# A change to a kernel

A Trainium2 kernel in raw Bass. Each change is traced through the code before it is run; then its result is given, and at the end why.

## The inputs

From the reference program:

~~~python
D_MODEL = 2048
BATCH = 1
SEQ = 256
DEPTH = 2
DEC_BATCH = 8
DEC_SEQ = 4
PAST_LEN = 2048
PAGE_SIZE = 128
N_MIXERS = 2
N_A_LAYERS = (DEPTH + 1) // 2
N_B_LAYERS = DEPTH // 2
A_HEADS = 8
A_DK = D_MODEL // (2 * A_HEADS)
A_DV = D_MODEL // A_HEADS
A_CHUNK = 64
B_EXPAND = 2
B_DINNER = B_EXPAND * D_MODEL
B_HEADDIM = 64
B_HEADS = B_DINNER // B_HEADDIM
B_GROUPS = 8
B_DSTATE = 128
B_DCONV = 4
B_CONV_DIM = B_DINNER + 2 * B_GROUPS * B_DSTATE
B_CHUNK = 128
D_FF = 5632
FFN_CONV = 3
EPS = 1e-6
kernel_name = 'hybrid_mlstm_mamba2_convffn_step'
F32 = jnp.float32
_drawn_inputs = setup_inputs
def setup_inputs(seed: int = 0) -> dict:
    key = jax.random.key(seed)
    ks = iter(jax.random.split(key, 48))
    def nrm(shape, scale):
        return scale * jax.random.normal(next(ks), shape, F32)
    a_cols = 2 * A_HEADS * A_DK + 2 * A_HEADS * A_DV + 2 * A_HEADS
    b_cols = B_DINNER + B_CONV_DIM + B_HEADS
    i_bias = nrm((N_A_LAYERS, A_HEADS), 0.1)
    f_bias = jnp.linspace(3.0, 6.0, A_HEADS, dtype=F32)[None] + nrm((N_A_LAYERS, A_HEADS), 0.1)
    dt0 = jnp.exp(jax.random.uniform(next(ks), (N_B_LAYERS, B_HEADS), F32, math.log(1e-3), math.log(1e-1)))
    b_dt_bias = dt0 + jnp.log(-jnp.expm1(-dt0))
    b_A_log = jnp.log(jax.random.uniform(next(ks), (N_B_LAYERS, B_HEADS), F32, 1.0, 16.0))
    return {
        'x_prompt': nrm((BATCH, SEQ, D_MODEL), 1.0),
        'x_sample': nrm((DEC_BATCH, DEC_SEQ, D_MODEL), 1.0),
        'state_mlstm_C': nrm((N_A_LAYERS, DEC_BATCH, A_HEADS, A_DK, A_DV), 0.3),
        'state_mlstm_n': nrm((N_A_LAYERS, DEC_BATCH, A_HEADS, A_DK), 0.3),
        'state_mlstm_m': nrm((N_A_LAYERS, DEC_BATCH, A_HEADS), 1.0),
        'state_ssm': nrm((N_B_LAYERS, DEC_BATCH, B_HEADS, B_HEADDIM, B_DSTATE), 0.5),
        'state_ssm_conv': nrm((N_B_LAYERS, DEC_BATCH, B_DCONV - 1, B_CONV_DIM), 1.0),
        'state_ffn_conv': nrm((DEPTH, DEC_BATCH, FFN_CONV - 1, 2 * D_FF), 1.0),
        'norm_mix': 1.0 + nrm((DEPTH, D_MODEL), 0.05),
        'norm_ffn': 1.0 + nrm((DEPTH, D_MODEL), 0.05),
        'norm_final': 1.0 + nrm((D_MODEL,), 0.05),
        'a_w_in': nrm((N_A_LAYERS, D_MODEL, a_cols), D_MODEL ** -0.5),
        'a_b_if': jnp.concatenate([i_bias, f_bias], axis=-1),
        'a_w_out': nrm((N_A_LAYERS, A_HEADS * A_DV, D_MODEL), (A_HEADS * A_DV) ** -0.5),
        'b_w_in': nrm((N_B_LAYERS, D_MODEL, b_cols), D_MODEL ** -0.5),
        'b_conv_w': nrm((N_B_LAYERS, B_DCONV, B_CONV_DIM), B_DCONV ** -0.5),
        'b_conv_b': nrm((N_B_LAYERS, B_CONV_DIM), 0.02),
        'b_dt_bias': b_dt_bias,
        'b_A_log': b_A_log,
        'b_D': 1.0 + nrm((N_B_LAYERS, B_HEADS), 0.1),
        'b_norm_w': 1.0 + nrm((N_B_LAYERS, B_DINNER), 0.05),
        'b_w_out': nrm((N_B_LAYERS, B_DINNER, D_MODEL), B_DINNER ** -0.5),
        'f_w_up': nrm((DEPTH, D_MODEL, 2 * D_FF), D_MODEL ** -0.5),
        'f_conv_w': nrm((DEPTH, FFN_CONV, 2 * D_FF), FFN_CONV ** -0.5),
        'f_conv_b': nrm((DEPTH, 2 * D_FF), 0.02),
        'f_w_down': nrm((DEPTH, D_FF, D_MODEL), D_FF ** -0.5),
    }
def setup_inputs(seed=0):
    import zlib
    import numpy as np
    out = dict(_drawn_inputs(seed))
    spreads = {}
    factors = {'f_conv_b': 3.875}
    for name, (base, spread) in spreads.items():
        noise = np.random.default_rng([zlib.crc32(name.encode()), seed]).standard_normal(out[name].shape)
        drawn = base * np.exp(spread * noise) if base else spread * noise
        out[name] = __import__('jax').numpy.asarray(drawn.astype(out[name].dtype))
    for name, factor in factors.items():
        out[name] = (out[name] * factor).astype(out[name].dtype)
    return out
~~~

## The kernel

This version passes the check below. Parts that the changes do not touch are left out, as marked.

~~~python
from contextlib import ExitStack
import numpy as np
import concourse.bass as bass
from concourse import mybir
F32 = mybir.dt.float32
F32R = mybir.dt.float32r
ACT = mybir.ActivationFunctionType
ALU = mybir.AluOpType
P = 128
D_MODEL = 2048
KT = D_MODEL // P
TP, NB, SL = 256, 8, 4
TS = NB * SL
T = TP + TS
A_HEADS, A_DK, A_DV = 8, 128, 256
B_HEADS, B_GROUPS = 64, 8
B_DINNER = 4096
D_FF = 5632
FT = D_FF // P
# ... lines 20 to 26 left out
SC = TP + P + TS
# ... lines 28 to 58 left out
class Count:
    def __init__(self, base, *terms):
        self.base, self.terms = base, terms
    def plus(self, n):
        return Count(self.base + n, *self.terms)
    def times(self, n):
        return Count(self.base * n, *[(r, s * n) for r, s in self.terms])
# ... lines 66 to 72 left out
    def value(self):
# ... lines 74 to 77 left out
def wait(eng, sem, count):
    if isinstance(count, int):
        count = Count(count)
    if count.base <= 0:
        return
    eng.wait_ge(sem, count.value)
# ... lines 84 to 89 left out
class Own:
    def __init__(self, eng, sem):
        self.eng, self.sem, self.n = eng, sem, 0
# ... lines 93 to 95 left out
    def sync(self):
        wait(self.eng, self.sem, self.n)
    def link(self, ins):
        self.mark(ins)
        self.sync()
def trunk(nc, d, o):
    with ExitStack() as ctx:
        def sb(name, shape, dt=F32, stack=ctx):
            return stack.enter_context(nc.sbuf_tensor(name, shape, dt))
        def sem(name):
            return ctx.enter_context(nc.semaphore(name))
# ... lines 107 to 114 left out
        future = sb("future", [P, SC])
        seg_keep = sb("seg_keep", [64, T])
        in_batch = sb("in_batch", [P, NB])
        head_ident = sb("head_ident", [P, 64])
        fold = sb("fold", [P, TS])
# ... lines 120 to 166 left out
        BP = 3 + TP + NB * (3 + SL)
        with ExitStack() as st:
# ... lines 169 to 172 left out
            b_s = sb("b_s", [P, NB, P], F32, st)
            b_sp = sb("b_sp", [P, P], F32, st)
            b_old = sb("b_old", [P, 6, NB * 3], F32, st)
# ... lines 176 to 190 stand in the diff
            b_x3 = sb("b_x3", [3 * TS, P], F32R, st)
            b_b3 = sb("b_b3", [3 * TS, P], F32R, st)
            b_bm = sb("b_bm", [3 * TS, NB, P], F32R, st)
# ... lines 194 to 196 left out
        a_qm = a_rows[:, 0, :].rearrange("p (b x) -> p b x", x=TS + SL)
        a_qm_of = [a_rows[:, 0, TS * b:TS * (b + 1)] for b in range(NB)]
        a_ys = a_rows[:, 1, 0:A_DV]
        a_nq = a_sum[:, P:P + TS]
# ... lines 201 to 209 stand in the diff
        raw_landed = [sem("raw_landed0"), sem("raw_landed1")]
        w_high, w_low, front_done, chunk_done, proj_taken, res_added = map(sem, (
            "w_high", "w_low", "front_done", "chunk_done", "proj_taken", "res_added"))
        consts_in, norm_w_in, y_weighted, y_ready, y_stored = map(sem, (
            "consts_in", "norm_w_in", "y_weighted", "y_ready", "y_stored"))
        x_in = [sem(f"x_in{n}") for n in range(len(X_PARTS))]
        ag_high, ag_low, front2_in, mid_in = map(sem, ("ag_high", "ag_low", "front2_in", "mid_in"))
        warm_ready = sem("warm_ready")
        act_own, dve_own, pool_own, pool_passed, pe_passed = map(sem, (
            "act_own", "dve_own", "pool_own", "pool_passed", "pe_passed"))
        squared, sq_added, mean_ready, eps_ready, root_ready = map(sem, (
            "squared", "sq_added", "mean_ready", "eps_ready", "root_ready"))
        hn_hi_ready, hn_lo_ready, rstd_ready, part_high, part_low, late_in = map(sem, (
            "hn_hi_ready", "hn_lo_ready", "rstd_ready", "part_high", "part_low", "late_in"))
        part_in = [[sem(f"part_in{c}_{n}") for n in range(3)] for c in range(2)]
        a_n_in, ga_exp, ga_onep, ga_ln, ga_logs, ga_rows, ga_turned, ga_done = map(sem, (
            "a_n_in", "ga_exp", "ga_onep", "ga_ln", "ga_logs", "ga_rows", "ga_turned", "ga_done"))
        a_sel_ready, a_scores, a_kv0, a_dlog, a_dexp, a_kv0_tok, a_probs, a_v1, a_v1_tok, a_vmask = map(sem, (
            "a_sel_ready", "a_scores", "a_kv0", "a_dlog", "a_dexp", "a_kv0_tok", "a_probs", "a_v1", "a_v1_tok",
            "a_vmask"))
        a_num, a_htmp, a_hhi, a_hlo, a_cupd, a_cadd, a_cp_ready = map(sem, (
            "a_num", "a_htmp", "a_hhi", "a_hlo", "a_cupd", "a_cadd", "a_cp_ready"))
        a_c_in, a_c_out = [sem("a_c_in0"), sem("a_c_in1")], [sem("a_c_out0"), sem("a_c_out1")]
        a_summed, a_padded = sem("a_summed"), sem("a_padded")
        a_cp_out, a_nm_out, a_steps, a_otanh, a_klow, a_yraw, a_ysr, ga_high, ga_low = map(sem, (
            "a_cp_out", "a_nm_out", "a_steps", "a_otanh", "a_klow", "a_yraw", "a_ysr", "ga_high", "ga_low"))
# ... lines 236 to 248 stand in the diff
        b_yst, b_decayed, b_sadd, b_spr, b_yg, b_gsq, b_gms, b_groot, b_gn, b_ghi, b_glo = map(sem, (
            "b_yst", "b_decayed", "b_sadd", "b_spr", "b_yg", "b_gsq", "b_gms", "b_groot", "b_gn", "b_ghi",
            "b_glo"))
        b_s_in, b_sT_in, b_s_out, b_sp_out, b_steps, b_xhigh, b_xlow, b_blow = map(sem, (
            "b_s_in", "b_sT_in", "b_s_out", "b_sp_out", "b_steps", "b_xhigh", "b_xlow", "b_blow"))
        def in_bank(c):
            return M1 + c.base - 4 if c.base in (4, 5) else c.base % 4
# ... lines 256 to 272 left out
        def _(sp):
            def load(c, src, cols):
                wait(sp, w_low, c.plus(-1).times(2))
                sp.dma_start(w_raw[:, c.base % 2, 0:cols], src).then_inc(raw_landed[c.base % 2], 16)
            sp.dma_start(norm_w[:], d["norm_w"]).then_inc(norm_w_in, 16)
            def load_part(c, src, n):
                cols = slice(n * PART, (n + 1) * PART)
                landed = part_in[c][n] if n < 3 else raw_landed[c]
                sp.dma_start(w_raw[:, c, cols], src[:, cols]).then_inc(landed, 16)
# ... lines 282 to 349 left out
        def _(pe):
            def gemm(c, bank, hi, lo, tiles, first=True, last=True, each=None, at=0, done=True, whole=True):
# ... lines 352 to 354 left out
                for k, t in enumerate(tiles):
# ... lines 356 to 359 left out
                    col = slice((at + k) * P, (at + k + 1) * P)
# ... lines 361 to 368 left out
            def mm(out, lhs, rhs, start=True, stop=True):
                return nc.tensor.matmul(out, lhs, rhs, start=start, stop=stop, skip_group_check=True)
# ... lines 371 to 391 left out
            for t in range(KT):
# ... lines 393 to 395 left out
                col, first, last = slice(t * P, (t + 1) * P), t == 0, t == KT - 1
# ... lines 397 to 541 left out
            def gate_columns_b():
                pe.wait_ge(gb_rows, 1)
# ... lines 544 to 551 left out
                mm(ps[:, M3, :], mean_mat[0:64, :], b_spread).then_inc(gb_turned, 1)
            def b_mix(u, p, j):
                bT, cT = b_io[:, p, 0, :], b_io[:, p, 1, :]
                if j == 0:
# ... lines 556 to 558 left out
                    wait(pe, b_sadd, u.times(8))
                    wait(pe, b_spr, u.times(4))
                    score_blocks(M0, bT, cT)
                    turn_blocks(M1, bT)
                    for k in range(4):
                        turn(ps[:, M2, k * P:(k + 1) * P], b_io[:, p, 2 + k, 0:P])
                        m = turn(ps[:, M3, k * P:(k + 1) * P], b_io[:, p, 2 + k, P:TP])
                    m.then_inc(b_cbx, 1)
                if j in (1, 3, 5, 7):
                    k = (j - 1) // 2
                    if j == 1:
                        wait(pe, b_xt_out, u.plus(1))
# ... lines 571 to 582 stand in the diff
                    for b in range(NB):
                        g = b % 4
                        m = mm(ps[TS * g:TS * (g + 1), M3, P:2 * P], b_cm_of[b], b_sT[:, b, :], b < 4, b >= 4)
                    m.then_inc(b_yraw, 1)
                if j in (2, 4, 6, 8):
                    k = (j - 2) // 2
                    wait(pe, b_wts, u.times(4).plus(k + 1))
                    wait(pe, b_xs_out, u.plus(1))
                    wait(pe, b_yg, u.times(4).plus(k))
                    wait(pe, b_ysr, u.times(4).plus(k + 1))
                    halves = [(slice(64 * e, 64 * (e + 1)), slice(k * P + 64 * e, k * P + 64 * (e + 1))) for e in range(2)]
                    for e, (rows, hc) in enumerate(halves):
                        mm(ps[rows, M2, 0:TP], b_xdt[:, 0, hc], b_dec[:, e, 0:TP], True, False)
                    for e, (rows, hc) in enumerate(halves):
# ... lines 597 to 606 stand in the diff
                    mm(ps[:, M3, 0:P], b_xw[:, 1, :], b_bt[:, 1, :], False, True).then_inc(b_yst, 1)
                if j == 9:
                    wait(pe, b_gsum, u.plus(1).times(2))
                    wait(pe, b_yg, u.plus(1).times(4))
                    mm(ps[:, M2, 0:T], mean_mat[:], b_io[:, p, 2, :], True, False)
                    wait(pe, b_gsq, u.plus(1).times(4))
                    mm(ps[:, M2, 0:T], mean_mat[:], b_io[:, p, 5, :], False, True).then_inc(b_gms, 1)
            def b_group(u, p, c, mixed, outs=None):
                for j in range(10):
                    if outs is not None:
# ... lines 617 to 620 left out
                        if with_out(p, j):
                            place = OUT_SLOTS[p].index(j)
                            first, second = b_place(u.base - 3 - u.base % 2), b_place(u.base - 2 - u.base % 2)
                            tiles = [*range(first, first + 4), *range(second, second + 4)]
# ... lines 625 to 629 left out
                    else:
                        wait(pe, proj_taken, u.times(10).plus(EA_BIN + j - 3))
                        gemm(c.plus(j), (N_BIN + 10 * p + j) % 4, hn_hi, hn_lo, range(KT))
# ... lines 633 to 639 stand in the diff
            b_out = b_out_hi, b_out_lo
            b_group(Count(0), 0, Count(C_BIN), None)
            b_group(Count(1), 1, Count(C_BIN + 10), Count(0))
# ... lines 643 to 674 left out
            mm(ps[:, M0, 0:T], mean_mat[:], work[:, 1, :], False, True).then_inc(mean_ready, 1)
        @block.scalar
        def _(act):
            own = Own(act, act_own)
# ... lines 679 to 689 left out
            def norm(k):
                wait(act, mean_ready, k + 1)
                A(rstd[:], ps[:, M0, 0:T], ACT.Sqrt, bias=eps[:, 0:1]).then_inc(root_ready, 1)
            def input_high(k, t):
                A(hn_hi[:, t, :], x[:, t, :], ACT.Copy, scale=norm_w[:, k, t:t + 1] if isinstance(t, int)
                  else norm_w[:, k, bass.ds(t, 1)]).then_inc(hn_hi_ready, 1)
            def new_tile(buf, t, added, sq, k):
                wait(act, res_added, added)
                wait(act, sq_added, sq.plus(-1))
                A(work[:, buf, :], x[:, t.value, :], ACT.Square).then_inc(squared, 1)
                if k == 4:
                    at = t.value
                    w = norm_w[:, 4, at:at + 1] if isinstance(at, int) else norm_w[:, 4, bass.ds(at, 1)]
                    A(x[:, at, :], x[:, at, :], ACT.Copy, scale=w).then_inc(y_weighted, 1)
                elif k is not None:
                    input_high(k, t.value)
            def down(c0, tiles_done, sq0, last=False, k=None):
                def pair(i, tail):
# ... lines 708 to 864 left out
            def ffn(layer, c0, ea0, ed0, k):
                first = 2 * FT * layer
                def half(h):
                    last = layer == 1 and h == 1
                    def pair(i, par, first_pair=False):
                        m = Count(first // 2 + par).add(h, FH).add(i, 2)
                        for j in range(2):
# ... lines 872 to 877 left out
                            if j == 1:
# ... lines 879 to 882 left out
                                A(packed(th), f_samples(gate)[:, :, 0:SL], ACT.Tanh).then_inc(f_gated, 1)
                            wait(act, proj_taken, n.plus(ea0 + 1))
                            w = lambda tap: f_conv[:, layer, n.value, tap:tap + 1]
                            A(f_u[:, s, 0:FP - 2], f_pad[:, s, 0:FP - 2], ACT.Identity, bias=w(3),
                              scale=w(0)).then_inc(f_tap0, 1)
                        wait(act, f_prod, m.plus(1))
                        A(act_hi[:, Count(par).add(i, 2).value, :], f_act[:, par, :], ACT.Copy).then_inc(f_ahi, 1)
# ... lines 890 to 902 left out
            def gates_b(j):
                if j == 3:
                    wait(act, proj_taken, EA_BGATE + 1)
                    own.link(A(b_rows[0:64, 1, :], b_rows[0:64, 1, :], ACT.Identity, bias=b_small[:, 0:1]))
                    A(b_amp[:], b_small[:, 1:2], ACT.Exp)
                    own.link(A(b_tmp[:, 0, :], b_rows[0:64, 1, :], ACT.Abs))
                    A(b_rows[0:64, 2, :], b_tmp[:, 0, :], ACT.Exp, scale=-1.0).then_inc(gb_exp, 1)
                if j == 4:
                    act.wait_ge(gb_onep, 1)
# ... lines 912 to 918 stand in the diff
            def gate_columns_b():
                act.wait_ge(gb_turned, 1)
                for n, col in enumerate((b_nac, b_dtc, b_end)):
                    src = ps[:, M1 if n < 2 else M2, 192 * (n % 2):192 * (n % 2) + 192].rearrange(
# ... lines 923 to 929 stand in the diff
                    m = A(b_fade[rows, :, :], ps[rows, M3, :].rearrange("p (m e b) -> p e m b", e=2, b=NB)[:, e, :, :],
                          ACT.Copy, scale=float(D_MODEL))
                m.then_inc(gb_done, 1)
                act.wait_ge(gb_done, 1)
            def b_first_tap(u, p, slot):
# ... lines 935 to 937 left out
                if j < 6:
                    wait(act, b_silu, n)
                    w = lambda tap: b_conv[:, n.value, tap:tap + 1]
                    A(b_u[:, 0:BP - 3], b_pad[:, j % 2, 0:BP - 3], ACT.Identity, bias=w(4), scale=w(0)).then_inc(b_tap0, 1)
                else:
                    wait(act, b_silu, u.times(6).plus(sum(t < 6 for t in B_SLOTS[:slot])))
                    wait(act, b_zready, u.times(4).plus(j - 6))
                    A(b_th[:, 0:T], b_io[:, p, j, :], ACT.Tanh, scale=0.5).then_inc(b_ztanh, 1)
# ... lines 946 to 950 left out
                    A(b_th[:, 0:BP - 3], b_u[:, 0:BP - 3], ACT.Tanh).then_inc(b_tanh, 1)
            def samples_high(n):
                wait(act, b_xwr, n.plus(1))
# ... lines 954 to 966 stand in the diff
                    A(b_bt[0:TS, 2, :], ps[0:TS, M1, 2 * P:3 * P], ACT.Copy).then_inc(b_cbx_out, 1)
# ... lines 968 to 982 stand in the diff
                    k = (j - 3) // 2
                    n = u.times(4).plus(k)
                    wait(act, b_yst, n.times(2).plus(2))
# ... lines 986 to 991 left out
            def b_norm_root(u):
                wait(act, b_gms, u.plus(1))
                A(b_r[:], ps[:, M2, 0:T], ACT.Sqrt, bias=eps[:, 0:1]).then_inc(b_groot, 1)
# ... lines 995 to 1036 left out
        def _(dve):
            own = Own(dve, dve_own)
            V = nc.vector
            STT, TT, TS_ = V.scalar_tensor_tensor, V.tensor_tensor, V.tensor_scalar
            def low_part(c, cols):
                s = c.base % 2
                TT(w_lo[:, s, cols], w_raw[:, s, cols], w_hi[:, s, cols].bitcast(F32), ALU.subtract).then_inc(w_low, 1)
# ... lines 1044 to 1052 left out
            def norm(k, between=None):
# ... lines 1054 to 1056 left out
                V.reciprocal(rstd[:], rstd[:]).then_inc(rstd_ready, 1)
# ... lines 1058 to 1144 left out
            row = lambda n: a_rows[0:8, n, :]
# ... lines 1146 to 1306 left out
            def ffn(layer, c0, n0, ea0, k):
                first = 2 * FT * layer
# ... lines 1309 to 1317 left out
                for s in range(4):
                    V.memset(f_pad[:, s, 0:2], 0.0).then_inc(f_conved, 1)
                def half(h):
                    last = layer == 1 and h == 1
                    def pair(i, par, first_pair=False):
                        m = Count(first // 2 + par).add(h, FH).add(i, 2)
                        for j in range(2):
# ... lines 1325 to 1332 left out
                            wait(dve, f_prefix, n.plus(first + 1))
                            src = ps[:, (c0 + s) % 4, 0:T]
                            TT(f_pad[:, s, 2:2 + TP], src[:, 0:TP], rstd[:, 0:TP], ALU.mult)
                            TT(f_samples(f_pad[:, s, :])[:, :, 2:], packed(src), packed(rstd), ALU.mult).then_inc(proj_taken, 1)
# ... lines 1337 to 1345 left out
                            wait(dve, f_tap0, n.plus(first + 1))
# ... lines 1347 to 1349 left out
                            wait(dve, f_tap1, n.plus(first + 1))
# ... lines 1351 to 1355 left out
                        TT(packed(prod), packed(prod), f_samples(v)[:, :, 0:SL], ALU.mult).then_inc(f_prod, 1)
                        wait(dve, f_ahi, m.plus(1))
                        t = Count(par).add(i, 2).value
                        TT(act_lo[:, t, :], f_act[:, par, :], act_hi[:, t, :].bitcast(F32), ALU.subtract).then_inc(f_alo, 1)
                    if h == 0:
                        pair(0, 0, True)
                        pair(0, 1)
                    with dve.Fori(0, FH // 2 - (h == 0)) as i:
                        for par in range(2):
                            pair(i + 1 if h == 0 else i, par)
                    down(Count(c0 + 2 * FH).add(h, C_FHALF), n0 + 2 * FH, last, 2 if layer == 0 and h == 1 else None)
                half(0)
                half(1)
            ffn(0, C_F0, N_F0, EA_F0, 1)
            dve.wait_ge(f_new_out, 16)
# ... lines 1371 to 1376 stand in the diff
            split(Count(C_BGATE + 2))
            norm(2)
            TT(b_rows[0:64, 1, :], ps[0:64, (N_BIN - 1) % 4, 0:T], rstd[0:64, :], ALU.mult).then_inc(proj_taken, 1)
            brow = lambda n: b_rows[0:64, n, :] if n < 3 else b_tmp[:, n - 3, :]
            def gates_b(j):
                if j == 3:
                    dve.wait_ge(gb_exp, 1)
                    TS_(brow(3), brow(2), 1.0, None, ALU.add).then_inc(gb_onep, 1)
                    dve.wait_ge(gb_onep, 1)
                    own.link(TS_(brow(0), brow(3), -1.0, None, ALU.add))
                    own.link(TT(brow(0), brow(2), brow(0), ALU.subtract))
                    own.link(V.reciprocal(brow(2), brow(3)))
                    own.link(TT(brow(0), brow(0), brow(2), ALU.mult))
                if j == 4:
                    dve.wait_ge(gb_ln, 1)
                    own.link(TT(brow(4), brow(4), brow(0), ALU.add))
                    own.link(STT(brow(1), brow(1), 0.0, brow(4), ALU.max, ALU.add))
# ... lines 1394 to 1401 stand in the diff
                if j == 5:
                    own.link(TS_(b_rows[0:64, 2, 0:TP], b_rows[0:64, 0, 0:TP], -1.0, b_rows[0:64, 0, TP - 1:TP], ALU.mult, ALU.add))
                    end = packed(brow(0))[:, :, SL - 1:SL].to_broadcast([64, NB, SL])
                    TT(packed(brow(2)), end, packed(brow(0)), ALU.subtract).then_inc(gb_logs, 1)
            def b_take(u, p, done, bank, slot):
                wait(dve, chunk_done, done)
                src = ps[:, bank, 0:T]
                j = B_SLOTS[slot]
                if j < 6:
                    wait(dve, b_prefix, u.times(6).plus(j + 1))
                    TT(b_pad[:, j % 2, 3:3 + TP], src[:, 0:TP], rstd[:, 0:TP], ALU.mult)
                    TT(b_samples(b_pad[:, j % 2, :])[:, :, 3:], packed(src), packed(rstd), ALU.mult).then_inc(proj_taken, 1)
                else:
                    TT(b_io[:, p, j, :], src, rstd[:], ALU.mult).then_inc(proj_taken, 1)
            def b_post(u, p, slot):
                j = B_SLOTS[slot]
                n = u.times(6).plus(j)
                if j < 6:
# ... lines 1420 to 1423 left out
                    STT(out, pad[:, 1:BP - 2], w(1), out, ALU.mult, ALU.add).then_inc(b_taps, 1)
                    wait(dve, b_taps, n.times(2).plus(1))
                    STT(out, pad[:, 2:BP - 1], w(2), out, ALU.mult, ALU.add).then_inc(b_taps, 1)
                    wait(dve, b_taps, n.times(2).plus(2))
                    STT(out, pad[:, 3:BP], w(3), out, ALU.mult, ALU.add).then_inc(b_conved, 1)
                else:
                    wait(dve, b_ztanh, u.times(4).plus(j - 6 + 1))
                    STT(b_io[:, p, j, :], b_th[:, 0:T], 1.0, b_io[:, p, j, :], ALU.add, ALU.mult).then_inc(b_zready, 1)
# ... lines 1432 to 1445 left out
            def b_mix(u, p, j):
                uv = u.value
                if j == 1:
                    wait(dve, b_cbx, u.plus(1))
                    wait(dve, b_xwr, u.times(4))
                    wait(dve, b_yst, u.times(8))
                    V.tensor_copy(b_cm[:, :, 0:SL], packed(b_io[:, p, 1, :])).then_inc(b_cmr, 1)
# ... lines 1453 to 1482 stand in the diff
                    if j == 2:
                        samples_low(n)
            def b_outputs(u, p, j):
                if j in (3, 5, 7, 9):
                    k = (j - 3) // 2
                    n = u.times(4).plus(k)
                    wait(dve, b_yst, n.times(2).plus(1))
                    y = b_io[:, p, 2 + k, :]
                    b_link(u, k + 1, STT(y, b_io[:, p, 2 + k, :], b_skip[:, n.value, 0:1], ps[:, M2, 0:T], ALU.mult, ALU.add))
                    wait(dve, b_zready, n.plus(1))
                    TT(b_io[:, p, 6 + k, :], y, b_io[:, p, 6 + k, :], ALU.mult).then_inc(b_yg, 1)
                    wait(dve, b_yst, n.times(2).plus(2))
                    wait(dve, b_decayed, n.plus(1))
                    for half in range(2):
                        s = b_s[:, 4 * half:4 * half + 4, :]
                        TT(s, s, ps[:, M0 + half, :].rearrange("p (b n) -> p b n", b=4), ALU.add).then_inc(b_sadd, 1)
# ... lines 1499 to 1503 left out
            def b_norm_scale(u, p, tiles=range(4)):
                for k in tiles:
                    tile = b_io[:, p, 6 + k, :]
                    STT(tile, tile, b_normw[:, u.times(4).plus(k).value, 0:1], b_r[:], ALU.mult, ALU.mult).then_inc(b_gn, 1)
            def b_norm_low(u, p, tiles=range(4)):
                for k in tiles:
                    wait(dve, b_ghi, u.times(4).plus(k + 1))
                    t = b_place(u.base) + k
                    TT(b_out_lo[:, t, :], b_io[:, p, 6 + k, :], b_out_hi[:, t, :].bitcast(F32),
                       ALU.subtract).then_inc(b_glo, 1)
            def b_group(u, p, c, mixed, outs=None):
                for j in range(10):
# ... lines 1516 to 1539 left out
                    if not out:
                        b_post(u, p, j)
                    if mixed is None:
# ... lines 1543 to 1549 stand in the diff
            b_group(Count(1), 1, Count(C_BIN + 10), Count(0))
            b_group(Count(2), 0, Count(C_BIN + 20), Count(1))
            b_group(Count(3), 1, Count(C_BIN + 30), Count(2))
# ... lines 1553 to 1579 left out
        def _(pool):
            G = nc.gpsimd
            own = Own(pool, pool_own)
            G.memset(eps[:], EPS).then_inc(eps_ready, 1)
            def until(sem, count):
                wait(pool, sem, count)
                if isinstance(count, Count) and count.terms:
                    pool.sem_inc(pool_passed, 1)
            def add_square(r, square):
                until(squared, r.plus(1))
                until(sq_added, r)
                G.tensor_tensor(sumsq[:], sumsq[:], square, ALU.add).then_inc(sq_added, 1)
# ... lines 1592 to 1623 left out
            def a_mix(u, p, j):
                if j == 0:
                    until(a_v1, u)
                    G.tensor_copy(a_sel[:], a_pick[:, bass.ds(u.value, 1)].to_broadcast([P, P])).then_inc(a_sel_ready, 1)
# ... lines 1628 to 1637 left out
                if j == 5:
# ... lines 1639 to 1641 left out
                    pool.dma_start(o["C_p"][u.value], a_cp[:]).then_inc(a_cp_out, 16)
# ... lines 1643 to 1653 left out
            def ffn(layer, k):
                first = 2 * FT * layer
                pool.wait_ge(f_old_in, 16 * (layer + 1))
                def half(h):
                    with pool.Fori(0, FH // 2) as i:
                        for s in range(4):
# ... lines 1660 to 1662 left out
                            G.tensor_copy(pad[:, :, 0:2], f_old[:, n.value, :].rearrange("p (b k) -> p b k", k=2)).then_inc(f_prefix, 1)
                            until(f_tap0, n.plus(first + 1))
                            G.tensor_copy(f_new[:, n.value, 0:2], f_pad[:, s, TP:TP + 2])
                            G.tensor_copy(f_new[:, n.value, 2:].rearrange("p (b k) -> p b k", k=2),
                                          pad[:, :, SL:SL + 2]).then_inc(f_kept, 1)
                with pool.Fori(0, 2) as h:
                    half(h)
                pool.wait_ge(f_kept, first + 2 * FT)
# ... lines 1671 to 1675 left out
            def load_state(n):
                pool.dma_start(b_sT[:], d["b_sT"][n.value]).then_inc(b_sT_in, 16)
# ... lines 1678 to 1684 left out
            def b_post(u, p, j):
# ... lines 1686 to 1693 left out
                G.tensor_copy(b_new[:, j, 3:].rearrange("p (b k) -> p b k", k=3), pad[:, :, SL:SL + 3]).then_inc(b_kept, 1)
                if j == 5:
                    until(b_prefix, n.plus(1))
                    if u.base < B_GROUPS - 1:
                        pool.dma_start(b_old[:], d["b_old"][u.plus(1).value]).then_inc(b_old_in, 16)
                    until(b_kept, n.plus(1))
                    pool.dma_start(o["bconv"][u.value], b_new[:]).then_inc(b_new_out, 16)
            def b_first(u, j):
                if j in (1, 2, 4, 6):
                    k = j // 2
                    n, uv, ch = u.times(4).plus(k), u.value, slice(k * P, (k + 1) * P)
                    until(b_xs_out, u.plus(1))
                    until(b_yst, n.times(2))
                    for b in range(3):
                        w = P if b < 2 else TS
                        m = G.tensor_tensor(b_xw[0:w, b, :].rearrange("p (h e) -> p h e", e=64),
                                            b_xdt[0:w, b, ch].rearrange("p (h e) -> p h e", e=64),
                                            b_end[0:w, uv, b, 2 * k:2 * k + 2].unsqueeze(2).to_broadcast([w, 2, 64]), ALU.mult)
                    m.then_inc(b_xwr, 1)
                if j in (1, 3, 5, 7):
                    k = (j - 1) // 2
                    n = u.times(4).plus(k)
                    until(b_s_out, n.times(16))
                    pool.dma_start(b_s[:], d["b_s"][n.value]).then_inc(b_s_in, 16)
                    if not (u.base == B_GROUPS - 1 and k == 3):
# ... lines 1719 to 1731 stand in the diff
                    G.tensor_tensor(b_bm[:], b_b3[:].bitcast(F32).unsqueeze(1).to_broadcast([3 * TS, NB, P]),
                                    in_batch[0:3 * TS, :].unsqueeze(2).to_broadcast([3 * TS, NB, P]), ALU.mult).then_inc(b_bmask, 1)
                if j in (2, 4, 6, 8):
# ... lines 1735 to 1741 stand in the diff
                if j in (3, 5, 7, 9):
                    k = (j - 3) // 2
                    n = u.times(4).plus(k)
                    until(b_sadd, n.plus(1).times(2))
                    pool.dma_start(o["ssm_s"][n.value], b_s[:]).then_inc(b_s_out, 16)
                    if k in (1, 2):
                        until(b_gsq, n.plus(1))
                        until(b_gsum, u.times(2).plus(k - 1))
                        G.tensor_tensor(b_io[:, p, 2, :], b_io[:, p, 2, :], b_io[:, p, 2 + k, :], ALU.add).then_inc(b_gsum, 1)
                    until(b_spr, n.plus(1))
                    pool.dma_start(o["ssm_p"][n.value], b_sp[:]).then_inc(b_sp_out, 16)
# ... lines 1753 to 1763 left out
                    if mixed is not None and j < 9:
                        b_mix(mixed, 1 - p, j + 1)
            pool.dma_start(b_old[:], d["b_old"][0]).then_inc(b_old_in, 16)
# ... lines 1767 to 1772 stand in the diff
                for n in range(2):
                    b_group(Count(2 + n, (i, 2)), n, Count(1 + n, (i, 2)))
            b_group(Count(6), 0, Count(5))
# ... lines 1776 to 1782 left out
def kernel(**inputs):
# ... lines 1784 to 1821 left out
    future = np.zeros((P, SC), np.float32)
# ... lines 1823 to 1831 left out
    ins = {
# ... lines 1833 to 1838 left out
        "head_ident": np.tile(np.eye(64, dtype=np.float32), (2, 1)),
# ... lines 1840 to 1887 left out
~~~

## The check

Each version is built for the chip and then run in the instruction-level simulator with its race detector on. The run must end, and the outputs must be finite and agree with the reference within bounds. A version can fail by a data race, a semaphore race, a deadlock, NaN or inf, wrong values, a read of memory that it has not written, or a refusal by the build. The simulator fills memory that was never written with NaN and refuses most reads of bytes that still belong to an earlier tile. The race detector takes semaphore waits and drains, with what follows from them, as order. Queue order serves between TensorE's matmuls and transposes, except in the row-tile case below; on another engine it does not order a compute instruction's write after an earlier compute instruction's read, whatever the distance. It also counts as data races, when nothing orders them, two engines on one PSUM bank and 32-partition quadrant, reads included; two matmuls from different row tiles of one tiling mode into one bank and quadrant; and two Pool instructions in which different Q7 cores both read or both write the same 16 partitions, the cores being counted from each operand's start partition. A wait on an engine's compute instruction covers its earlier compute instructions. Most reads of SBUF or PSUM bytes last written under another tensor's name are refused, padding included.

## Change 1, to the kernel above

~~~diff
--- before.py
+++ after.py
@@ -176,15 +176,15 @@
             b_new = sb("b_new", [P, 6, (1 + NB) * 3], F32, st)
             b_pad = sb("b_pad", [P, 2, BP], F32, st)
             b_u = sb("b_u", [P, BP], F32, st)
-            b_rows = sb("b_rows", [P, 3, T], F32, st)
-            b_nac2 = sb("b_nac2", [P, T], F32R, st)
+            b_rows = sb("b_rows", [P, 4, T], F32, st)
+            b_cmask = sb("b_cmask", [P, T], F32, st)
+            b_ys = sb("b_ys", [P, P], F32, st)
             b_amp = sb("b_amp", [64, 1], F32, st)
             b_fade = sb("b_fade", [P, 32, NB], F32, st)
             b_eas = sb("b_eas", [P, 64], F32, st)
             b_nac = sb("b_nac", [P, B_GROUPS, 3, 8], F32, st)
             b_dtc = sb("b_dtc", [P, B_GROUPS, 3, 8], F32, st)
             b_end = sb("b_end", [P, B_GROUPS, 3, 8], F32, st)
-            b_sel = sb("b_sel", [P, 2, P], F32R, st)
             b_cb = sb("b_cb", [P, SC], F32, st)
             b_dec = sb("b_dec", [P, 2, SC], F32, st)
             b_bt = sb("b_bt", [P, 3, P], F32, st)
@@ -201,9 +201,9 @@
         b_tmp = b_xdt[0:64, 0:2, 0:T]
         b_ea4 = b_xdt[0:64, 0, 0:P].rearrange("p (j t) -> p j t", j=4)
         b_spread = b_xdt[0:64, 1, 0:64 * NB]
-        b_cm = b_rows[:, 1, :].rearrange("p (b x) -> p b x", x=TS + SL)
-        b_cm_of = [b_rows[:, 1, TS * b:TS * (b + 1)] for b in range(NB)]
-        b_ys = b_rows[:, 2, 0:P]
+        b_cm = b_cmask[:].rearrange("p (b x) -> p b x", x=TS + SL)
+        b_cm_of = [b_cmask[:, TS * b:TS * (b + 1)] for b in range(NB)]
+        decays = nc.dram_tensor("decays", (B_HEADS, T), F32, kind="Internal").ap()
         b_th = work[:, :, :].rearrange("p a t -> p (a t)")[:, 0:BP]
         ps = ctx.enter_context(nc.psum_tensor("ps", [P, 8, 512], F32))
         M0, M1, M2, M3 = 4, 5, 6, 7
@@ -236,13 +236,14 @@
         f_old_in, f_prefix, f_tap0, f_tap1, f_conved, f_gated, f_silu, f_prod, f_ahi, f_alo, f_kept, f_new_out = map(sem, (
             "f_old_in", "f_prefix", "f_tap0", "f_tap1", "f_conved", "f_gated", "f_silu", "f_prod", "f_ahi", "f_alo",
             "f_kept", "f_new_out"))
-        gb_exp, gb_onep, gb_ln, gb_logs, gb_rows, gb_turned, gb_done, gb_high, gb_low = map(sem, (
-            "gb_exp", "gb_onep", "gb_ln", "gb_logs", "gb_rows", "gb_turned", "gb_done", "gb_high", "gb_low"))
+        gb_exp, gb_onep, gb_ln, gb_logs, gb_rows, gb_turned, gb_done, gb_stored = map(sem, (
+            "gb_exp", "gb_onep", "gb_ln", "gb_logs", "gb_rows", "gb_turned", "gb_done", "gb_stored"))
+        b_row_in = [sem("b_row_in0"), sem("b_row_in1")]
         b_old_in, b_prefix, b_tap0, b_taps, b_conved, b_tanh, b_silu, b_kept, b_new_out, b_ztanh, b_zready = map(sem, (
             "b_old_in", "b_prefix", "b_tap0", "b_taps", "b_conved", "b_tanh", "b_silu", "b_kept", "b_new_out",
             "b_ztanh", "b_zready"))
-        b_cbx, b_cbx_out, b_xt_out, b_xs, b_xs_out, b_bmask, b_selr, b_rowsr, b_dlog, b_dexp, b_wts, b_xwr = map(sem, (
-            "b_cbx", "b_cbx_out", "b_xt_out", "b_xs", "b_xs_out", "b_bmask", "b_selr", "b_rowsr", "b_dlog", "b_dexp",
+        b_cbx, b_cbx_out, b_xt_out, b_xs, b_xs_out, b_bmask, b_cbm, b_dlog, b_dexp, b_wts, b_xwr = map(sem, (
+            "b_cbx", "b_cbx_out", "b_xt_out", "b_xs", "b_xs_out", "b_bmask", "b_cbm", "b_dlog", "b_dexp",
             "b_wts", "b_xwr"))
         gb_faded, gb_spread, b_cmr, b_yraw, b_ysr, b_gsum = map(sem, (
             "gb_faded", "gb_spread", "b_cmr", "b_yraw", "b_ysr", "b_gsum"))
@@ -571,12 +572,6 @@
                         for n in range(4):
                             m = turn(ps[0:TS, M2, n * P:(n + 1) * P], b_io[:, p, 2 + n, TP:T])
                         m.then_inc(b_xs, 1)
-                        wait(pe, b_cbx_out, u.plus(1))
-                    else:
-                        wait(pe, b_sadd, u.times(8).plus(2 * k))
-                    wait(pe, b_selr, u.times(4).plus(k + 1))
-                    mm(ps[:, M0, 0:T], b_sel[:, 0, :], b_nac2[:])
-                    mm(ps[:, M1, 0:T], b_sel[:, 1, :], b_nac2[:]).then_inc(b_rowsr, 1)
                     wait(pe, b_cmr, u.plus(1))
                     wait(pe, b_spr, u.times(4).plus(k))
                     wait(pe, b_sT_in, u.times(4).plus(k + 1).times(16))
@@ -597,10 +592,11 @@
                         mm(ps[rows, M2, P:TP], b_xdt[:, 1, hc], b_dec[:, e, TP:TP + P], False, False)
                     for e, (rows, hc) in enumerate(halves):
                         mm(ps[rows, M2, TP:T], b_xdt[:, 2, hc], b_dec[:, e, TP + P:SC], False, False)
-                    mm(ps[:, M2, TP:T], b_ys, fold[:], False, True).then_inc(b_yst, 1)
+                    mm(ps[:, M2, TP:T], b_ys[:], fold[:], False, True).then_inc(b_yst, 1)
                     wait(pe, b_xlow, u.times(4).plus(k + 1))
                     wait(pe, b_bmask, u.plus(1))
                     wait(pe, b_spr, u.times(4).plus(k))
+                    wait(pe, b_sadd, u.times(8).plus(2 * k))
                     for half in range(2):
                         mm(ps[:, M0 + half, :], b_x3[:], b_bm[:, 4 * half:4 * half + 4, :])
                     mm(ps[:, M3, 0:P], b_xw[:, 0, :], b_bt[:, 0, :], True, False)
@@ -633,7 +629,6 @@
                     if mixed is not None:
                         if j == 0 and u.base == 1:
                             pe.wait_ge(gb_done, 1)
-                            pe.wait_ge(gb_low, 1)
                         b_mix(mixed, 1 - p, j)
                     elif j == 8:
                         gate_columns_b()
@@ -912,7 +907,6 @@
                     A(b_tmp[:, 1, :], b_tmp[:, 0, :], ACT.Ln).then_inc(gb_ln, 1)
                 if j == 6:
                     act.wait_ge(gb_logs, 1)
-                    A(b_nac2[0:64, :], b_rows[0:64, 0, :], ACT.Copy).then_inc(gb_high, 1)
                     A(b_rows[0:64, 2, :], b_rows[0:64, 2, :], ACT.Exp, scale=-1.0).then_inc(gb_rows, 1)
                     A(b_ea4, b_rows[0:64, 0, TP:T].unsqueeze(1).to_broadcast([64, 4, TS]), ACT.Exp,
                       scale=-1.0).then_inc(gb_faded, 1)
@@ -923,7 +917,7 @@
                         "p (b g h) -> p g b h", b=3, g=B_GROUPS)
                     for b in range(3):
                         w = P if b < 2 else TS
-                        A(col[0:w, :, b, :], src[0:w, :, b, :], ACT.Copy)
+                        A(col[0:w, :, b, :], src[0:w, :, b, :], ACT.Copy, scale=-1.0 if n == 0 else 1.0)
                 A(b_eas[:], ps[:, M2, 192:256], ACT.Copy)
                 for e in range(2):
                     rows = slice(64 * e, 64 * (e + 1))
@@ -954,13 +948,11 @@
                 A(b_x3[0:TS, :], b_xw[0:TS, 2, :], ACT.Copy)
                 A(b_x3[TS:2 * TS, :], b_xw[0:TS, 2, :], ACT.Copy).then_inc(b_xhigh, 1)
             def b_mix(u, p, j):
+                uv = u.value
                 if j == 1:
                     wait(act, b_cbx, u.plus(1))
-                    wait(act, b_wts, u.times(4))
                     wait(act, b_yst, u.times(8))
                     wait(act, b_bmask, u)
-                    A(b_cb[:, 0:TP + P], ps[:, M0, 0:TP + P], ACT.Copy)
-                    A(b_cb[0:TS, TP + P:SC], ps[0:TS, M0, TP + P:SC], ACT.Copy)
                     A(b_bt[:, 0:2, :], ps[:, M1, 0:2 * P].rearrange("p (b e) -> p b e", b=2), ACT.Copy)
                     for n in (0, 2):
                         A(b_b3[n * TS:(n + 1) * TS, :], ps[0:TS, M1, 2 * P:3 * P], ACT.Copy)
@@ -968,15 +960,22 @@
                 if j in (2, 4, 6, 8):
                     k = (j - 2) // 2
                     n = u.times(4).plus(k)
+                    wait(act, b_yst, n.times(2))
+                    wait(act, b_row_in[k % 2], u.times(2).plus(k // 2 + 1).times(16))
+                    for e in range(2):
+                        row, col = b_rows[:, 2 * (k % 2) + e, :], lambda b, w: b_nac[0:w, uv, b, 2 * k + e:2 * k + e + 1]
+                        A(b_dec[:, e, 0:TP], row[:, 0:TP], ACT.Relu, bias=col(0, P))
+                        A(b_dec[:, e, TP:TP + P], row[:, P:TP], ACT.Relu, bias=col(1, P))
+                        m = A(b_dec[0:TS, e, TP + P:SC], row[0:TS, TP:T], ACT.Relu, bias=col(2, TS))
+                    m.then_inc(b_dlog, 1)
+                    wait(act, b_dlog, n.plus(1))
+                    A(b_dec[:], b_dec[:], ACT.Exp, scale=-1.0).then_inc(b_dexp, 1)
                     wait(act, b_yraw, n.plus(1))
-                    wait(act, b_yst, n.times(2))
                     for e in range(2):
                         head = n.times(2).plus(e).value
                         col = slice(head, head + 1) if isinstance(head, int) else bass.ds(head, 1)
                         m = A(b_ys[:, 64 * e:64 * (e + 1)], ps[:, M3, P + 64 * e:P + 64 * (e + 1)], ACT.Copy, scale=b_eas[:, col])
                     m.then_inc(b_ysr, 1)
-                    wait(act, b_dlog, u.times(4).plus(k + 1))
-                    A(b_dec[:], b_dec[:], ACT.Exp, scale=-1.0).then_inc(b_dexp, 1)
                     if k == 0:
                         samples_high(n)
                 if j in (3, 5, 7, 9):
@@ -1371,6 +1370,7 @@
             wait(dve, mean_ready, 3)
             for s in range(2):
                 V.memset(b_pad[:, s, 0:3], 0.0).then_inc(b_conved, 1)
+            own.link(TS_(future[:], future[:], 0.0, None, ALU.is_equal))
             V.memset(b_cb[:], 0.0)
             V.memset(b_dec[:], 0.0)
             V.memset(b_xdt[:, 2, :], 0.0)
@@ -1394,8 +1394,6 @@
                     own.link(TS_(brow(4), brow(1), b_amp[:], None, ALU.mult))
                     own.link(V.tensor_tensor_scan(brow(0), seg_keep[:], brow(4), 0.0, ALU.mult, ALU.add))
                 if j == 7:
-                    dve.wait_ge(gb_high, 1)
-                    TT(b_nac2[64:P, :], b_rows[0:64, 0, :], b_nac2[0:64, :].bitcast(F32), ALU.subtract).then_inc(gb_low, 1)
                     dve.wait_ge(gb_faded, 1)
                     TT(b_spread.rearrange("p (h b) -> p h b", b=NB), head_ident[0:64, :].unsqueeze(2).to_broadcast([64, 64, NB]),
                        b_ea4[:, 0, SL - 1:TS:SL].unsqueeze(1).to_broadcast([64, 64, NB]), ALU.mult).then_inc(gb_spread, 1)
@@ -1453,30 +1451,21 @@
                     TT(heads(b_xdt[:, 0, :]), heads(ps[:, M2, :]), b_dtc[:, uv, 0, :].unsqueeze(2).to_broadcast([P, 8, 64]), ALU.mult)
                     TT(heads(b_xdt[:, 1, :]), heads(ps[:, M3, :]), b_dtc[:, uv, 1, :].unsqueeze(2).to_broadcast([P, 8, 64]),
                        ALU.mult).then_inc(b_xt_out, 1)
+                    TT(b_cb[:, 0:TP + P], ps[:, M0, 0:TP + P], future[:, 0:TP + P], ALU.mult)
+                    TT(b_cb[0:TS, TP + P:SC], ps[0:TS, M0, TP + P:SC], future[0:TS, TP + P:SC], ALU.mult).then_inc(b_cbm, 1)
                     wait(dve, b_cbx_out, u.plus(1))
                     TT(b_b3[TS:2 * TS, :], b_bt[0:TS, 2, :], b_b3[0:TS, :].bitcast(F32), ALU.subtract).then_inc(b_blow, 1)
                 if j == 2:
                     wait(dve, b_xs, u.plus(1))
                     TT(heads(b_xdt[0:TS, 2, :]), heads(ps[0:TS, M2, :]),
                        b_dtc[0:TS, uv, 2, :].unsqueeze(2).to_broadcast([TS, 8, 64]), ALU.mult).then_inc(b_xs_out, 1)
-                if j in (2, 4, 6, 8):
-                    k = (j - 2) // 2
-                    n = u.times(4).plus(k)
-                    wait(dve, b_rowsr, n.plus(1))
-                    wait(dve, b_yst, n.times(2))
-                    for e in range(2):
-                        col = lambda b, w: b_nac[0:w, uv, b, 2 * k + e:2 * k + e + 1]
-                        STT(b_dec[:, e, 0:TP], ps[:, M0 + e, 0:TP], col(0, P), future[:, 0:TP], ALU.subtract, ALU.max)
-                        STT(b_dec[:, e, TP:TP + P], ps[:, M0 + e, P:TP], col(1, P), future[:, TP:TP + P], ALU.subtract, ALU.max)
-                        m = STT(b_dec[0:TS, e, TP + P:SC], ps[0:TS, M0 + e, TP:T], col(2, TS), future[0:TS, TP + P:SC],
-                                ALU.subtract, ALU.max)
-                    m.then_inc(b_dlog, 1)
             def samples_low(n):
                 wait(dve, b_xhigh, n.plus(1))
                 TT(b_x3[2 * TS:3 * TS, :], b_xw[0:TS, 2, :], b_x3[0:TS, :].bitcast(F32), ALU.subtract).then_inc(b_xlow, 1)
             def b_weights(u, j):
                 if j in (2, 4, 6, 8):
                     n = u.times(4).plus((j - 2) // 2)
+                    wait(dve, b_cbm, u.plus(1))
                     wait(dve, b_cbx_out, u.plus(1))
                     wait(dve, b_dexp, n.plus(1))
                     TT(b_dec[:], b_dec[:], b_cb[:].unsqueeze(1).to_broadcast([P, 2, SC]), ALU.mult).then_inc(b_wts, 1)
@@ -1543,7 +1532,7 @@
                         gates_b(j)
                 if mixed is None:
                     dve.wait_ge(gb_done, 1)
-                    own.link(V.memset(b_rows[:, 1, :], 0.0))
+                    own.link(V.memset(b_cmask[:], 0.0))
                 else:
                     b_norm_root(mixed)
             b_group(Count(0), 0, Count(C_BIN), None)
@@ -1719,13 +1708,15 @@
                         until(b_yraw, n.plus(1))
                         load_state(n.plus(1))
             def b_mix(u, p, j):
-                def select(k):
+                def load_rows(k):
                     n = u.times(4).plus(k)
-                    until(b_rowsr, n)
-                    G.tensor_copy(b_sel[:], head_ident[:, bass.ds(u.times(8).plus(2 * k).value, 2)].unsqueeze(2)
-                                  .to_broadcast([P, 2, P])).then_inc(b_selr, 1)
+                    until(b_dlog, n.plus(-1))
+                    first = n.times(2).value
+                    pair = slice(first, first + 2) if isinstance(first, int) else bass.ds(first, 2)
+                    pool.dma_start(b_rows[:, 2 * (k % 2):2 * (k % 2) + 2, :],
+                                   decays[pair, :].unsqueeze(0).to_broadcast([P, 2, T])).then_inc(b_row_in[k % 2], 16)
                 if j == 0:
-                    select(0)
+                    load_rows(0)
                 if j == 1:
                     until(b_cbx_out, u.plus(1))
                     until(b_blow, u.plus(1))
@@ -1735,7 +1726,7 @@
                     k = (j - 2) // 2
                     n = u.times(4).plus(k)
                     if k < 3:
-                        select(k + 1)
+                        load_rows(k + 1)
                     until(b_s_in, n.plus(1).times(16))
                     dec = b_fade[:, n.value, :].unsqueeze(2).to_broadcast([P, NB, P])
                     G.tensor_tensor(b_s[:], b_s[:], dec, ALU.mult).then_inc(b_decayed, 1)
@@ -1767,6 +1758,9 @@
             load_state(Count(0))
             b_fill(Count(0), 0)
             b_group(Count(0), 0, None)
+            pool.wait_ge(gb_logs, 1)
+            pool.dma_start(decays[:, :], b_rows[0:64, 0, :]).then_inc(gb_stored, 16)
+            pool.wait_ge(gb_stored, 16)
             pool.wait_ge(gb_done, 1)
             b_group(Count(1), 1, Count(0))
             with pool.Fori(0, 2) as i:
~~~

### Trace

1. Hunks in order.
   - Buffers: `b_rows` goes from 3 to 4 rows. `b_cmask` and `b_ys` become tensors of their own. `b_nac2` and `b_sel` go. A DRAM tensor `decays` (64, 288) appears.
   - Semaphores: `gb_high`, `gb_low`, `b_selr`, `b_rowsr` go; `gb_stored`, `b_row_in` (two), `b_cbm` come.
   - PE: the row-broadcast matmuls into M0/M1 and two waits go. A `b_sadd` wait moves to even j, `b_ys[:]` is an operand, and the `gb_low` wait goes.
   - ACT: no `b_nac2` copy; `b_nac` is negated; `b_cb` copies and the `b_wts` wait go; Relu and Exp now build `b_dec` before `b_ys`.
   - DVE: `future` becomes a 0/1 mask, `b_cb` is a masked product, the `b_dec` subtraction goes, and the memset moves to `b_cmask`.
   - Pool: `load_rows` replaces `select`; `decays` is stored first.

2. Space and names. Per partition: `b_rows` +1152, `b_cmask` +1152, `b_ys` +512, minus `b_nac2` 1152 and `b_sel` 1024, so +640 bytes. The growth is small and the total cannot be formed. Semaphores: four out, four in.

3. Is the arithmetic the same? Before: exp(-max(row - col, future)), times the score. Now `b_nac` holds -col (`scale=-1.0 if n == 0`), so Relu gives max(row - col, 0), Exp with scale -1 gives at most 1, and the mask multiplies the score. `future` starts as `np.zeros((P, SC))`; its fill is left out. The old `max` with future required 0 where a query may see a key and something large elsewhere, which `is_equal` 0.0 turns into 1 and 0. No inf can appear, as the Exp argument is at most 0. Rows 32..127 of the last block keep the zero memset: Exp makes 1 there, and `b_cb`, zero there, makes 0 again. The values agree.

4. Does the `future` rewrite hit a live reader? Layer A's use lies before ffn(0), and DVE has passed `mean_ready` 3, behind that whole chain. `own.link` waits for the write, so the later `b_cb` products read the new mask. Elementwise in place, source and destination start at the same address. Closed.

5. Who writes `decays`, and when is it read? Scan row `brow(0)` is linked before j 5, whose last op raises `gb_logs`. Pool waits `gb_logs` 1, stores 64 x 288, and waits `gb_stored` 16, the full DMA count, which the Trainium skill's DMA page makes the point where data has landed. Only then does `b_group(Count(1), ...)` start loads. The name is the same on both sides.

6. Can the first loads overwrite `b_rows` too early? Load n=0 fills rows 0,1; n=1 fills rows 2,3; neither waits on `b_dlog` (bases -1 and 0). Row readers: DVE before `gb_logs`; ACT's Exp of row 2 and `b_ea4`; PE's gate turns, which raise `gb_turned`. ACT raises `gb_done` after `gb_turned`, and Pool waits `gb_done`. The store's own read is covered by `gb_stored`. Row 1 no longer holds `b_cm`, nor row 2 `b_ys`, so later loads clobber nothing.

7. Slot reuse. For n, `until(b_dlog, n.plus(-1))` means ACT finished step n-2, the last reader of slot n%2 (n = 4u+k, so k's parity is n's). Run: n=2 waits 1; n=5 waits 4; n=31 waits 30. ACT's wait `u.times(2).plus(k // 2 + 1).times(16)`: u=0,k=0 gives 16; u=0,k=2 gives 32; u=3,k=1 gives 112; u=7,k=3 gives 256. The parity-1 loads before u=3 number 6, the next makes 7 x 16 = 112. Could load n+2 help satisfy the wait for n? It is issued only after `b_dlog` n+1, which ACT raises after that wait passed. One DMA per semaphore is in flight.

8. Heads: `n.times(2)` = 8u+2k, two rows, matching `b_nac[..., uv, b, 2k+e]`. Destination [128,2,288], source broadcast [128,2,288]; a repeated source is allowed by the skill's DMA page, and the destination names each byte once, dim 0 stepping partitions.

9. ACT writing `b_dec`. Step n waits `b_yst` 2n: PE finished step n-1's matmuls, which waited on `b_wts` n, so DVE's in-place product is done too. For n=0 the DVE memset precedes `gb_logs`, which ACT awaited. Exp reads after `wait(act, b_dlog, n.plus(1))`, an increment on the last of six Relus, covering the earlier five. `b_nac` was written by ACT itself, and `act.wait_ge(gb_done, 1)` stands before use. Bias slices are [w,1] per-partition operands, legal for ACT.

10. `b_cb` on DVE: does u+1's write pass u's reads in `b_weights`? At j=1 DVE waits `b_yst` 8u, whose last increments follow PE's wait on `b_wts` 4u. So the read is complete, though the direct `b_wts` wait left ACT. The read side waits `b_cbm` u+1. Only one operand of each product is PSUM.

11. Banks. DVE reads M0 for `b_cb` after `b_cbx`. The next M0 write by PE is at j=2, after `b_wts` 4u+1, which DVE raises after `b_cbm`. M1's ACT reads end at `b_cbx_out`, and `b_weights` waits for that too, so the dropped PE wait is replaced. For k=1..3 the moved `b_sadd` 8u+2k keeps DVE's state adds ahead of the M0/M1 rewrite. While DVE reads M0, ACT is on M1 and PE goes to M2/M3 only after `b_xt_out`. Quiet.

12. M3 columns P:2P: PE at k+1 follows its own even step, which waited `b_ysr`. `b_ys`: all 128 rows and both halves are written by ACT before `b_ysr`; the rewrite waits `b_yst` 2n. `b_cmask` is zeroed with a link before `b_cmr` copies; 8 x 36 = 288 columns fit.

13. Removed DVE wait `b_yst` 2n: does `samples_low` still trail PE's `b_x3` read? It waits `b_xhigh`, raised by ACT after `b_yst`; ordered.

14. Deadlock? ACT at j=2 now needs `b_row_in`, loaded at Pool j=0, then `b_yraw`, which needs `b_cmr`, `b_spr` and `b_sT_in`, none behind ACT's j=2. Pool's load for k+1 wants `b_dlog` 4u+k, raised in the previous step. DVE's `b_xs_out` precedes `samples_low`. No cycle appears. The line placing Pool's `b_mix` j=0 is left out, but `select(0)` stood in the same place.

15. Weighing: no fault was met. The riskiest new access is the DMA into `b_rows` slots under ACT's Relus, closed by `until(b_dlog, n.plus(-1))` and by `gb_done` for the first two. The forecast is a pass, with residual doubt in the unprinted fill of `future`.

Verdict before the run: it passes the check (chance of passing: 84 in 100).

### Result

The version passed the check. It also gave the right result on a Trainium2 chip.

## Why change 1 passed

A near version produced NaN or inf:

~~~text
NonfiniteError: dt.float32@b_rows_set+288:[[1152, 128], [1, 256]]_acted has 841 nonfinite elements, 2.5665283203125%
~~~

From that version to this one (the hunks that bear on the fault; 2 others are left out):

~~~diff
--- before.py
+++ after.py
@@ -918,5 +918,5 @@
                     for b in range(3):
                         w = P if b < 2 else TS
-                        A(col[0:w, :, b, :], src[0:w, :, b, :], ACT.Copy)
+                        A(col[0:w, :, b, :], src[0:w, :, b, :], ACT.Copy, scale=-1.0 if n == 0 else 1.0)
                 A(b_eas[:], ps[:, M2, 192:256], ACT.Copy)
                 for e in range(2):
@@ -965,8 +965,10 @@
                     for e in range(2):
                         row, col = b_rows[:, 2 * (k % 2) + e, :], lambda b, w: b_nac[0:w, uv, b, 2 * k + e:2 * k + e + 1]
-                        A(b_dec[:, e, 0:TP], row[:, 0:TP], ACT.Exp, bias=col(0, P), scale=-1.0)
-                        A(b_dec[:, e, TP:TP + P], row[:, P:TP], ACT.Exp, bias=col(1, P), scale=-1.0)
-                        m = A(b_dec[0:TS, e, TP + P:SC], row[0:TS, TP:T], ACT.Exp, bias=col(2, TS), scale=-1.0)
-                    m.then_inc(b_dexp, 1)
+                        A(b_dec[:, e, 0:TP], row[:, 0:TP], ACT.Relu, bias=col(0, P))
+                        A(b_dec[:, e, TP:TP + P], row[:, P:TP], ACT.Relu, bias=col(1, P))
+                        m = A(b_dec[0:TS, e, TP + P:SC], row[0:TS, TP:T], ACT.Relu, bias=col(2, TS))
+                    m.then_inc(b_dlog, 1)
+                    wait(act, b_dlog, n.plus(1))
+                    A(b_dec[:], b_dec[:], ACT.Exp, scale=-1.0).then_inc(b_dexp, 1)
                     wait(act, b_yraw, n.plus(1))
                     for e in range(2):
@@ -1467,5 +1469,5 @@
                     wait(dve, b_cbx_out, u.plus(1))
                     wait(dve, b_dexp, n.plus(1))
-                    STT(b_dec[:], b_dec[:], 1.0, b_cb[:].unsqueeze(1).to_broadcast([P, 2, SC]), ALU.min, ALU.mult).then_inc(b_wts, 1)
+                    TT(b_dec[:], b_dec[:], b_cb[:].unsqueeze(1).to_broadcast([P, 2, SC]), ALU.mult).then_inc(b_wts, 1)
                     if j == 2:
                         samples_low(n)
~~~

The change could most easily have broken in the decay exponent. Row minus column of a cumulative sum is negative where a later key faces an earlier query. `ACT.Relu, bias=col(0, P)` clamps it at 0 first, with `b_nac` negated by `scale=-1.0 if n == 0 else 1.0`. Then `ACT.Exp, scale=-1.0` sees no argument above 0, and the 0/1 `future` inside `b_cb` removes the pairs not allowed.

The near version ran `ACT.Exp, bias=col(0, P), scale=-1.0` unclamped, so a future pair gave exp of a positive sum. Its `ALU.min` against 1.0 came only afterwards, in DVE's product behind `wait(dve, b_dexp, n.plus(1))`. The message fits that line: offset 288 with partition step 1152 (4 x 288) is row 1 of `b_rows`, and 256 columns are `row[:, 0:TP]`, so likely e=1 at an even k. 841 of 128 x 256 = 32768 is 2.5665%.

The rule comes from the check as stated (a version fails by "NaN or inf") and from the message, which names the activation result itself and not an output. A later min would turn inf into 1.0, so the near version's final values might be sound on a chip (not run).

The new row buffer is kept right by `until(b_dlog, n.plus(-1))` and, for the first two loads, by `pool.wait_ge(gb_done, 1)`.

The trace in hindsight. The forecast was right. Step 3 decided it: it established that the Exp argument is at most 0, the property that the near version lacked. Steps 5 to 7 closed the DRAM round trip and slot reuse; their counts recompute: 16, 32, 112 and 256 for `b_row_in`, and 30 for `b_dlog` at n=31.



Step 3 rested on the left-out fill of `future`, step 4 on layer A's unprinted use of it, and step 14 on the left-out line that places Pool's `b_mix` at j=0. The passing run settles those doubts for the simulator, and the right result on a chip covers the values there.

To carry over. When a max before an exponential is replaced by a multiplicative mask, check that the exponential's argument is still bounded before the activation runs; a min or mask afterwards does not stop a checker that inspects each intermediate result.
